# A change to a kernel

A Trainium2 kernel in raw Bass. Each change is traced through the code before it is run; then its result is given, and at the end why.

## The inputs

From the reference program:

~~~python
D_MODEL = 1024
BATCH = 1
SEQ = 256
DEPTH = 2
GRID_W = 64
CTX_LEN = 256
HEAD_DIM = 64
AXIS_DIM = HEAD_DIM // 2
ROPE_THETA = 10000.0
EPS = 1e-6
Q_BLOCK = 128
N_MOD = 6
GLA_HEADS = 4
GLA_DK = 64
GLA_DV = 128
GLA_GATE_RANK = 16
GLA_GATE_NORM = 16.0
GLA_CHUNK = 64
ATT_HEADS = 8
ATT_KV_HEADS = 2
SWA_HEADS = 16
SWA_KV_HEADS = 2
SWA_WINDOW = 128
MOE_GROUPS = 4
MOE_EXPERTS_PER_GROUP = 4
MOE_TOPK = 2
D_EXPERT = 256
EVEN_WIDTHS = (GLA_HEADS * GLA_DK, GLA_HEADS * GLA_DK, GLA_HEADS * GLA_DV, GLA_HEADS * GLA_DV,
               2 * GLA_GATE_RANK, ATT_HEADS * HEAD_DIM, ATT_KV_HEADS * HEAD_DIM, ATT_KV_HEADS * HEAD_DIM)
EVEN_IN = sum(EVEN_WIDTHS)
EVEN_MIX = GLA_HEADS * GLA_DV + ATT_HEADS * HEAD_DIM
ODD_Q = SWA_HEADS * HEAD_DIM
ODD_KV = SWA_KV_HEADS * HEAD_DIM
ODD_IN = ODD_Q + 2 * ODD_KV
ODD_MIX = ODD_Q
N_EVEN = (DEPTH + 1) // 2
N_ODD = DEPTH // 2
DEPTH_2 = 4
N_MIXERS = 4
RMS_EPS = 1e-6
NEG_INF = -1e30
TINY = 1e-30
A_HEADS = D_MODEL // HEAD_DIM
def setup_inputs(seed=0):
    out = dict(first_inputs(seed))
    for name, value in second_inputs(seed + 1).items():
        if name != "x":
            out[name + "_2"] = value
    return out
def setup_inputs(seed=0):
    import zlib
    import numpy as np
    out = dict(_drawn_inputs(seed))
    spreads = {}
    factors = {'norm_mix': 2.797,
     'gla_gate_b': 2.914,
     'gla_out_norm': 5.802,
     'att_q_norm': 8.0,
     'att_k_norm': 8.0,
     'swa_sink': 8.0,
     'swa_q_norm': 8.0,
     'swa_k_norm': 8.0,
     'router_group_b': 55.698,
     'router_expert_b': 18.489,
     'a_cmp_pos_k_2': 14.43,
     'b_sub_gain_2': 29.808,
     'norm_ffn': 3.551,
     'norm_post_2': 4.157}
    for name, (base, spread) in spreads.items():
        noise = np.random.default_rng([zlib.crc32(name.encode()), seed]).standard_normal(out[name].shape)
        drawn = base * np.exp(spread * noise) if base else spread * noise
        out[name] = jnp.asarray(drawn.astype(out[name].dtype))
    for name, factor in factors.items():
        out[name] = (out[name] * factor).astype(out[name].dtype)
    return out
~~~

## The kernel

This version passes the check below. Parts that the changes do not touch are left out, as marked.

~~~python
from contextlib import ExitStack
import numpy as np
import concourse.bass as bass
from concourse import mybir
F32 = mybir.dt.float32
F32R = mybir.dt.float32r
U32 = mybir.dt.uint32
ACT = mybir.ActivationFunctionType
ALU = mybir.AluOpType
AX = mybir.AxisListType
P = 128
S = 256
D = 1024
KT = D // P
LAT, CTX = 0, 1
NT = 2 * S // P
# ... lines 17 to 23 left out
HD = 64
QSCALE = HD ** -0.5
N_MOD = 6
# ... lines 27 to 37 stand in the diff
LAMBDA_INIT = 0.8 - 0.6 * float(np.exp(-0.3))
IN_BLOCKS = {2: 7, 3: 8, 4: 7, 5: 8}
# ... lines 40 to 54 left out
TILE_ORDER = tile_order(TILES)
# ... lines 56 to 59 left out
UNIT_ORDER = tile_order(UNITS)
# ... lines 61 to 67 left out
    at, out = 0, {}
# ... lines 69 to 72 left out
SMALL, N_SMALL = fields([
    ("cond", KT * 2), ("mod_b", 2 * 48), ("norm_mix", 2 * KT), ("norm_ffn", 2 * KT), ("norm_pre", 4 * KT),
    ("gate_b", 4), ("att_q", HD), ("att_k", HD), ("swa_q", HD), ("swa_k", HD), ("gla_norm", GLA_DV),
    ("sub_gain", 2 * HD), ("router_b", 2 * 20), ("sink", 16), ("lam", 4 * HD), ("pos_k", 16), ("pos_v", 16),
# ... lines 77 to 86 stand in the diff
    [("mod_early", 2 * MOD_EARLY), ("in0", 9 + 2 * MOD_BETWEEN), ("mod_late", 2 * (MOD_STEPS - MOD_EARLY - MOD_BETWEEN)), ("out0", 4),
     ("experts0", len(RING_CHUNKS)),
# ... lines 89 to 93 left out
def const_arrays():
    p = np.arange(P)
    t = np.arange(S).reshape(LT, P)
    k = np.arange(S)
    dist = t[:, :, None] - k[None, None, :]
    causal = np.where(dist >= 0, -dist, NEG)
    inv = (np.float32(10000.0) ** (-np.arange(0, 32, 2, dtype=np.float32) / np.float32(32))).astype(np.float32)
# ... lines 101 to 111 stand in the diff
    cd = t[:, :, None] - end[None, None, :]
    sl = np.array(alibi(16))
# ... lines 114 to 118 left out
    const = np.concatenate([np.eye(P), pack(causal), pack(rope), pick, pack(masks)], 1)
    before = (p[:, None] < p[None, :]).astype(np.float32)
# ... lines 121 to 151 left out
def host_layout(a):
# ... lines 153 to 186 left out
    for at in range(0, P, 32):
# ... lines 188 to 206 left out
    const, late, dilated = const_arrays()
# ... lines 208 to 212 left out
class Banks:
    def __init__(self, banks, full, free):
        self.banks, self.full, self.free = banks, full, free
        self.fills = self.drains = 0
    def take(self, pe):
        n = self.fills
        if n >= len(self.banks):
            pe.wait_ge(self.free, n - len(self.banks) + 1)
        self.fills += 1
        return self.banks[n % len(self.banks)]
    def drained(self, pe, fills=None):
        fills = self.fills if fills is None else fills
        if fills:
            pe.wait_ge(self.free, fills)
    def filled_bank(self, eng):
        self.drains += 1
        eng.wait_ge(self.full, self.drains)
        return self.banks[(self.drains - 1) % len(self.banks)]
class Seen:
    def __init__(self, eng):
        self.eng, self.count = eng, {}
    def next(self, semaphore, n=1):
        self.count[semaphore.name] = self.count.get(semaphore.name, 0) + n
        self.eng.wait_ge(semaphore, self.count[semaphore.name])
# ... lines 237 to 239 left out
def build_program(nc, d_x, d_ctx, d_w, d_small, d_post, d_const, d_late, d_dilated, d_out, layers=6):
    with ExitStack() as stack:
        def sb(name, *shape):
            return stack.enter_context(nc.sbuf_tensor(name, [P, *shape], F32))
        def sem(name):
            return stack.enter_context(nc.semaphore(name))
        def shared(dtype):
            return [nc.sbuf_tensor(f"{name}_{dtype.name}", [P, *shape], dtype)
                    for name, shape in (("x", (NT, D)), ("ring", (SLOTS, HALF)), ("hT", (KT * 2 * S,)),
                                        ("Z", (NT * 2336,)), ("mix", (NT, D)), ("arena", (8200,)))]
        bank = [stack.enter_context(nc.psum_tensor(f"bank{i}", [P, 512], F32)) for i in range(8)]
        with ExitStack() as zone:
            x, ring, hT_flat, Z, mix, arena = (zone.enter_context(t) for t in shared(F32))
# ... lines 253 to 259 stand in the diff
        scratch = sb("scratch", 1024)
        stat = sb("stat", 768)
# ... lines 262 to 283 left out
        def cn(name):
            lo, hi = CONST[name]
            return const[:, lo:hi]
# ... lines 287 to 293 stand in the diff
        band = late("band").rearrange("p (t k) -> p t k", t=LT)
        cmp_bias = late("cmp_bias").rearrange("p (t n) -> p t n", t=LT)
# ... lines 296 to 308 left out
        a_full, a_free = sem("a_full"), sem("a_free")
        s_full, s_free = sem("s_full"), sem("s_free")
        v_full, v_free = sem("v_full"), sem("v_free")
        masks_loaded = sem("masks_loaded")
# ... lines 313 to 319 left out
        sums_ready = sem("sums_ready")
# ... lines 321 to 326 left out
        x_ready = sem("x_ready")
        heads_ready = sem("heads_ready")
# ... lines 329 to 334 stand in the diff
        max_ready = sem("max_ready")
        probs_ready = sem("probs_ready")
# ... lines 337 to 340 left out
        pairs_full, pairs_free = sem("pairs_full"), sem("pairs_free")
# ... lines 342 to 358 left out
        dve_step = sem("dve_step")
# ... lines 360 to 375 left out
        A = Banks(bank[0:4], a_full, a_free)
        SC = Banks(bank[4:6], s_full, s_free)
        V = Banks(bank[6:8], v_full, v_free)
# ... lines 379 to 384 left out
        stick_sum = [arena[:, 5632 + 768 * b:6400 + 768 * b] for b in range(2)]
        stick_p = [hT_spare[:, 768 * b:768 * (b + 1)] for b in range(2)]
# ... lines 387 to 392 stand in the diff
        moe_at = {}
        zs = {0: Z[:, :].rearrange("p (t n) -> p t n", t=NT),
# ... lines 395 to 406 left out
        mod_rows_late = mix[:, 0:NT, 768:896]
        qT = ar(0, 1024).rearrange("p (f t) -> p f t", f=2)
# ... lines 409 to 414 stand in the diff
        kst = rows[:, 0:1024].rearrange("p (d f j k) -> p d f j k", d=2, f=2, j=2)
        state = rows[:, 1024:2048].rearrange("p (d f v) -> p d f v", d=2, f=2)
# ... lines 417 to 442 left out
        blk = [ar(4096 + 960 * b, 960).rearrange("p (l n) -> p l n", l=16) for b in range(2)]
# ... lines 444 to 462 left out
        head_ss = stat[:, 320:400]
# ... lines 464 to 504 left out
        def _(act):
            seen = Seen(act)
            def drain(*copies, func=ACT.Copy):
                b = A.filled_bank(act)
                for dst, src, scale, bias in copies:
                    f = func if bias is None else ACT.Identity
                    i = nc.scalar.activation(dst, src(b), f, scale=scale, bias=0.0 if bias is None else bias)
                i.then_inc(a_free, 1)
            mod_copies = [0]
            def mod_copy(rows, n=1):
                for _ in range(min(n, MOD_STEPS - mod_copies[0])):
                    mod_copies[0] += 1
                    act.wait_ge(mod_full, mod_copies[0])
                    nc.scalar.activation(rows, mod_bank[:, :].rearrange("p (j n) -> p j n", j=4), ACT.Copy).then_inc(mod_copied, 1)
            tables = [None]
            def log_exp():
                if tables[0] != "log_exp":
                    nc.scalar.preload_act_table_set("natural_log_exp_and_others")
                    tables[0] = "log_exp"
# ... lines 524 to 749 left out
            def first_layer(i):
# ... lines 751 to 786 left out
                def after(n, t):
                    whole["y", i, n, t] = A.drains
# ... lines 789 to 800 left out
                if i == 0:
# ... lines 802 to 806 left out
                    whole["gates2", 0] = A.drains
# ... lines 808 to 814 left out
                whole["gates2", i] = A.drains
                route_exps(i)
                chunk_high(STREAM["experts1"][0] + 1)
                grouped_experts()
            def gla():
# ... lines 820 to 846 stand in the diff
            def attention_heads(i):
                if i == 0:
                    q_features(aq, 4, NT, QSCALE)
                    for v in range(2):
                        drain((ak[:, v * 512:(v + 1) * 512], lambda b: b[:, :], 1.0, None))
                    for s in range(2):
                        keys = 512 if s == 0 else 256
                        n_u = LT * 8
                        for u in range(n_u + 2):
# ... lines 856 to 858 left out
                            if u < n_u:
                                seen.next(max_ready)
                                exp_probs(u, bank[2 + u % 4][:, 0:keys], p_ring[u % 3][:, 0:keys], s * 16 + u).then_inc(probs_ready, 1)
# ... lines 862 to 865 left out
                else:
                    for v in range(2):
                        drain((ak[:, v * 512:(v + 1) * 512], lambda b: b[:, :], 1.0, None))
                    q_features(aq, 8, LT, QSCALE)
                    n_u = LT * 16
                    for u in range(n_u + 2):
# ... lines 872 to 874 left out
                        if u < n_u:
                            seen.next(max_ready)
                            exp_probs(u, bank[2 + u % 4][:, :], p_ring[u % 3][:, 0:512], u, scale=head_rstd[:, root_of(u):root_of(u) + 1])
                            nc.scalar.activation(esink[:, u:u + 1], sm("sink")[:, u % 16:u % 16 + 1], ACT.Exp,
                                                 bias=nmax[:, u:u + 1]).then_inc(probs_ready, 1)
# ... lines 880 to 932 left out
            def sparse():
# ... lines 934 to 942 left out
                nc.scalar.activation(gates.rearrange("p (t n) -> p t n", t=LT), zs[2][:, :, 3584:3632], ACT.Exp,
                                     scale=-1.0).then_inc(cmp_out, 1)
# ... lines 945 to 1000 left out
                def head_sums(g):
                    act.wait_ge(head_values, g + 1)
                    for n in range(4):
                        at = slice(g % 2 * 512 + n * 2 * HD, g % 2 * 512 + (n + 1) * 2 * HD)
                        m = nc.scalar.activation(weighed[:, n * 2 * HD:(n + 1) * 2 * HD], mix[:, g // 2, at], ACT.Square,
                                                 accum_out=head_ss[:, 4 * g + n:4 * g + n + 1])
                    m.then_inc(sums_ready, 1)
# ... lines 1008 to 1059 left out
        def _(pe):
# ... lines 1061 to 1113 left out
            def mod_late(n):
                for _ in range(min(n, MOD_STEPS - mod_steps[0])):
                    mod_step(mod_rows_late)
# ... lines 1117 to 1216 left out
            def gate_row_products(i, T, which):
                for s in range(T // LT):
                    for h in range(2):
# ... lines 1220 to 1224 left out
                        m.then_inc(a_full, 1)
            def head_features(src, n_ft, T):
                per = 4 // T
                for j in range(n_ft // per):
                    b = A.take(pe)
                    for n in range(per):
                        for t in range(T):
                            i = nc.tensor.transpose(b[:, (n * T + t) * P:(n * T + t + 1) * P], src(t, j * per + n), ident)
                    i.then_inc(a_full, 1)
            def attend(n_u, score, turn, weigh, lag_events, lead=2, between=None, paired=False, turned=A, filler=DENSE, last=None,
# ... lines 1235 to 1238 left out
                for step in range(n_u + lead + 1):
# ... lines 1240 to 1256 left out
                    if step > lead:
                        turned.drained(pe, pT_at[step - lead - 1])
                        weigh(step - lead - 1)
            def turn_blocks(src, n, b):
                for j in range(n):
                    i = nc.tensor.transpose(b[:, j * P:(j + 1) * P], src[:, j * P:(j + 1) * P], ident)
# ... lines 1263 to 1280 stand in the diff
                        for f in range(2):
                            for odd in range(2):
                                r = slice(64 * odd, 64 * odd + 64)
                                o = (n * 2 + f) * P
                                i = nc.tensor.matmul(banks[odd][:, o:o + P], left(f)[r, keys], right(f)[r, queries],
                                                     start=True, stop=True)
                                if n == 1 and f == 1:
                                    i.then_inc(pairs_full, 1)
                for s in range(2):
                    at = [slice(s * S + j * P, s * S + (j + 1) * P) for j in range(2)]
# ... lines 1291 to 1339 stand in the diff
                                i = nc.tensor.matmul(b[:, h * P:(h + 1) * P], a[:, s, js, h, :],
                                                     z[:, 2 * s + js, 512 + h * P:512 + (h + 1) * P],
                                                     start=(s == CTX and h == 0 and js == 0), stop=(js == 1), skip_group_check=True)
# ... lines 1343 to 1345 left out
            def first_attention(i):
                if i == 0:
# ... lines 1348 to 1351 left out
                    A.drained(pe)
                    q4 = aq.rearrange("p (f t) -> p f t", f=4)
                    k4 = ak[:, 0:1024].rearrange("p (v t) -> p v t", v=2)
                    for s in range(2):
                        keys = 512 if s == 0 else 256
# ... lines 1357 to 1410 left out
            def ranks(i, T, n):
# ... lines 1412 to 1415 left out
                for d in range(1, T):
                    nc.tensor.matmul(b[:, n * d:n * T], dense[:, 0:P], picks[:, 0:n * (T - d)], start=False, stop=(d == T - 1),
                                     skip_group_check=True)
# ... lines 1419 to 1825 left out
            def stick():
# ... lines 1827 to 1838 left out
                def suffix(s):
                    seen.next(stick_soft)
                    for n in range(2):
                        b, soft = ST.banks[(2 * s + n) % 6], stick_sum[s % 2][:, 384 * n:384 * (n + 1)]
                        nc.tensor.matmul(b[:, 0:384], later_sum, soft, start=False, stop=False, skip_group_check=True)
                        nc.tensor.matmul(b[:, P:2 * P], whole_sum, soft[:, 2 * P:3 * P], start=False, stop=True,
                                         skip_group_check=True).then_inc(stick_summed, 1)
# ... lines 1846 to 1881 left out
        def _(dve):
            seen = Seen(dve)
            own = {}
            ve = nc.vector
            def signal(ins, semaphore):
                ins.then_inc(semaphore, 1)
                own[semaphore.name] = own.get(semaphore.name, 0) + 1
                return own[semaphore.name]
            def then(ins, semaphore=dve_step):
                dve.wait_ge(semaphore, signal(ins, semaphore))
# ... lines 1892 to 1933 left out
            def rows_low(t, name="project"):
                high, low = split_views(name, LT)
                for h in range(2):
                    at = (slice(None), slice(4 * h, 4 * h + 4), slice(t * P, (t + 1) * P))
                    dve.wait_ge(a_free, split_drains[features_split[0]])
# ... lines 1939 to 1941 left out
            def modulation(lo, hi, scaled):
# ... lines 1943 to 1945 left out
                for i, which in scaled:
                    col = 48 * i + (8, 32)[which]
# ... lines 1948 to 1950 left out
            def head_squares(src, H, d, at, last=False):
                then(ve.tensor_tensor(scratch2[:, 0:H * d], src, src, ALU.mult))
                then(ve.tensor_reduce(head_ss[:, at:at + H], scratch2[:, 0:H * d].rearrange("p (h d) -> p h d", h=H), AX.X, ALU.add),
                     sums_ready if last else dve_step)
# ... lines 1955 to 1960 left out
            def rotate(src, H, t, turned):
# ... lines 1962 to 1968 left out
                ve.tensor_tensor(x1, tmp[0], tmp[1], ALU.subtract)
                then(ve.tensor_tensor(x2, tmp[2], tmp[3], ALU.add))
# ... lines 1971 to 1978 stand in the diff
                    inv_root()
                scale_heads(z[:, t, 1536:2176], 10, HD, 10 * t)
                gain_heads(z[:, t, 1536:2048], 8, sm("att_q"))
                gain_heads(z[:, t, 2048:2176], 2, sm("att_k"))
                if t < LT:
                    rotate(z[:, t, 1536:2176], 10, t, mix[:, :, 0:512])
                n = twice(mix[:, t, 512:768], z[:, t, 2048:2176], 2)
                if t == NT - 1:
                    signal(n, heads_ready)
            def heads_second(first):
# ... lines 1989 to 1995 left out
                dve.wait_ge(a_free, whole["k", 1])
# ... lines 1997 to 2009 left out
                for half in range(2):
                    at = slice(512 * half, 512 * (half + 1))
                    for t in range(LT):
                        dve.wait_ge(a_free, whole["q", 1, half, t])
# ... lines 2014 to 2021 left out
                        dve.wait_ge(heads_ready if t == LT - 1 else dve_step, signal(m, heads_ready if t == LT - 1 else dve_step))
                    for t in range(LT):
# ... lines 2024 to 2029 stand in the diff
                        at = slice((2 * d + f) * 512, (2 * d + f + 1) * 512)
# ... lines 2031 to 2042 stand in the diff
                            n = ve.tensor_tensor_scan(cum[:, d, f, s, 1:S + 1], X[0][:, lo:lo + S], X[1][:, lo:lo + S], 0.0,
                                                      ALU.add, ALU.subtract)
                then(n)
                def halves(v, m):
                    w = v.rearrange("p g (b two m) -> p g b two m", two=2, m=m)
# ... lines 2048 to 2091 stand in the diff
                        signal(n, pairs_free)
                dve.wait_ge(pairs_free, own["pairs_free"])
                decayed(0)
# ... lines 2095 to 2125 stand in the diff
                    then(ve.tensor_copy(mix[:, t, 0:512], b[:, :]), v_free)
                    head_squares(mix[:, t, 0:512], 4, GLA_DV, 4 * t, t == NT - 1)
# ... lines 2128 to 2134 left out
            def attention_first():
                for s in range(2):
                    keys = 512 if s == 0 else 256
# ... lines 2138 to 2197 left out
            def routing(i, T):
                L = route[:, 0:20 * T].rearrange("p (t n) -> p t n", t=T)
                gl, el = L[:, :, 0:4], L[:, :, 4:20]
# ... lines 2201 to 2211 left out
                bias = sm("router_b")[:, 20 * i:20 * i + 20]
# ... lines 2213 to 2748 left out
        def _(pool):
# ... lines 2750 to 2805 left out
            if layers > 1:
                pool.wait_ge(gla_done, 1)
                pool.dma_start(phase[:, 0:N_LATE], d_late).then_inc(late_loaded, 16)
                pool.wait_ge(late_loaded, 16)
                nc.gpsimd.tensor_copy(earlier[:, :], late("before")).then_inc(earlier_ready, 1)
# ... lines 2811 to 2822 left out
            for i in range(2, layers):
# ... lines 2824 to 2837 left out
                if i == 2 and layers > 4:
                    pool.dma_start(rows[:, 0:N_DILATED], d_dilated).then_inc(dilated_loaded, 16)
        @block.sync
        def _(sp):
            n_early = SMALL["lam"][0]
# ... lines 2843 to 2855 stand in the diff
                                 post_row[:, :].unsqueeze(1).broadcast_to([P, TILES, D])).then_inc(sent_cleared, 16)
                slot = tenancy[n][0]
                if n >= SLOTS:
                    sp.wait_ge(*tenancy[n - SLOTS][1:])
                at = n if n < STREAM["experts0"][1] else n + AFTER_TILES if n < STREAM["experts1"][1] else n + AFTER_UNITS
                sp.dma_start(ring[:, slot, :], d_w[at]).then_inc(slot_full[slot], 16)
            def tile_loads():
                first = STREAM["experts0"][0]
                spare = {}
                def load_part(c):
                    part, j = TILE_ORDER[c]
                    if c >= M_SLOTS:
                        sp.wait_ge(tile_used, c - M_SLOTS + 1)
                    elif c < SLOTS:
                        sp.wait_ge(*tenancy[first + c - SLOTS][1:])
# ... lines 2871 to 2876 left out
                    sp.dma_start(tile_raw(c), src).then_inc(tile_full(c)[0], 16)
                def load_x(j):
                    if j < TILES:
                        if j >= 2:
                            sp.wait_ge(xt_full, 2 * (j - 1))
                        sp.dma_start(sent_x[j % 2], sent[j * P:(j + 1) * P, :]).then_inc(sent_loaded[j % 2], 16)
                for c in range(SLOTS):
                    load_part(c)
                sp.wait_ge(rows_sent, 16 * 2 * NT)
                sp.wait_ge(places_ready, 2)
# ... lines 2887 to 2897 left out
            def unit_loads():
# ... lines 2899 to 2901 left out
                def load_part(c):
                    part, u = UNIT_ORDER[c]
# ... lines 2904 to 2957 left out
~~~

## The check

Each version is built for the chip and then run in the instruction-level simulator with its race detector on. The run must end, and the outputs must be finite and agree with the reference within bounds. A version can fail by a data race, a semaphore race, a deadlock, NaN or inf, wrong values, a read of memory that it has not written, or a refusal by the build. The simulator fills memory that was never written with NaN and refuses most reads of bytes that still belong to an earlier tile. The race detector takes semaphore waits and drains, with what follows from them, as order. Queue order serves between TensorE's matmuls and transposes, except in the row-tile case below; on another engine it does not order a compute instruction's write after an earlier compute instruction's read, whatever the distance. It also counts as data races, when nothing orders them, two engines on one PSUM bank and 32-partition quadrant, reads included; two matmuls from different row tiles of one tiling mode into one bank and quadrant; and two Pool instructions in which different Q7 cores both read or both write the same 16 partitions, the cores being counted from each operand's start partition. A wait on an engine's compute instruction covers its earlier compute instructions. Most reads of SBUF or PSUM bytes last written under another tensor's name are refused, padding included.

## Change 1, to the kernel above

~~~diff
--- before.py
+++ after.py
@@ -27,11 +27,15 @@
 MOD_STEPS = 2 * N_MOD * D // 512
 MOD_EARLY = 2 * D // 512
 MOD_BETWEEN = 4
-MOD_GATES, MOD_START, MOD_LEVEL = 1, 2, 2
+MOD_GATES, MOD_START = 1, 2
+MOD_LEVELS = [1, 2, 2, 2, 2, 2, 2, 0]
 GLA_H, GLA_DK, GLA_DV = 4, 64, 128
 GLA_GATE_NORM = 16.0
 GATE_RANK = 16
-LEVELS = [128, 64, 32, 16, 8, 4, 2, 1]
+LEVELS = [64, 32, 16, 8, 4, 2, 1, 128]
+MASKED = [m for m in LEVELS if m < 64]
+PLAIN = [n for n, m in enumerate(LEVELS) if m >= 64]
+N_MASKS = len(MASKED) * P
 NE, NG, EPG = 16, 4, 4
 FE = 256
 CMP_N, CMP_L, CMP_ST = (S - 32) // 16 + 1, 32, 16
@@ -77,10 +81,10 @@
     ("router_w", 2 * KT * 20), ("lr_w", KT * 32), ("gl_w", KT * 48), ("gate_w", 2 * 256),
     ("w2_k", 2 * 128), ("w2_v", 2 * 64)])
 CONST, N_CONST = fields([("ident", P), ("causal", LT * S), ("rope", LT * 64), ("pick", 2),
-                         ("gla_masks", 2 * 7 * P)])
+                         ("gla_masks", N_MASKS)])
 LATE, N_LATE = fields([("band", LT * 512), ("cmp_bias", LT * 16 * CMP_N), ("cmp_valid", LT * CMP_N),
                        ("before", P), ("one", 1), ("iota", P), ("e128", NE), ("e15", NE), ("spare", 8), ("fold32", 20), ("fold64", 48)])
-PHASE = max(2 * 7 * P, N_LATE)
+PHASE = max(N_MASKS, N_LATE)
 DILATED, N_DILATED = fields([("dilated", 3 * LT * S), ("earlier_keys", P), ("later_sum", P), ("whole_sum", P),
                               ("dilated_q", 6)])
 STREAM, N_LOADS = fields(
@@ -101,11 +105,10 @@
     row, col = (np.arange(S) // 64).astype(np.float32), (np.arange(S) % 64).astype(np.float32)
     ang = np.stack([row[:, None] * inv, col[:, None] * inv], 1)
     rope = np.stack([np.cos(ang), np.sin(ang)], 1).reshape(LT, P, 64)
-    masks = np.zeros((2, 7, P, P))
-    for n, m in enumerate(LEVELS[1:]):
+    masks = np.zeros((len(MASKED), P, P))
+    for n, m in enumerate(MASKED):
         blk, right = p // (2 * m), (p // m) % 2
-        fwd = (blk[:, None] == blk[None, :]) & (right[:, None] == 0) & (right[None, :] == 1)
-        masks[0, n], masks[1, n] = fwd, fwd.T
+        masks[n] = (blk[:, None] == blk[None, :]) & (right[:, None] != right[None, :])
     band = np.zeros((LT, P, 512))
     band[:, :, :S] = np.where(np.abs(dist) <= 128, 0.0, NEG)
     end = CMP_ST * np.arange(CMP_N) + CMP_L - 1
@@ -253,7 +256,7 @@
         x_r, ring_low, hT_r, Z_r, mix_r, arena_r = (stack.enter_context(t) for t in shared(F32R))
         ring_high = stack.enter_context(nc.sbuf_tensor("ring_high", [P, SLOTS, HALF], F32R))
         rows = sb("rows", 2 * D)
-        const = sb("const", N_CONST - 2 * 7 * P)
+        const = sb("const", N_CONST - N_MASKS)
         phase = sb("phase", PHASE)
         small = sb("small", N_SMALL)
         post_row = sb("post_row", D)
@@ -287,7 +290,7 @@
         ident = cn("ident")
         causal = cn("causal").rearrange("p (t k) -> p t k", t=LT)
         rope = cn("rope").rearrange("p (t c a f) -> p t c a f", t=LT, c=2, a=2)
-        gla_masks = phase[:, 0:2 * 7 * P].rearrange("p (d l t) -> p d l t", d=2, l=7).bitcast(U32)
+        gla_masks = phase[:, 0:N_MASKS].rearrange("p (l t) -> p l t", t=P).bitcast(U32)
         def late(name):
             lo, hi = LATE[name]
             return phase[:, lo:hi]
@@ -329,6 +332,8 @@
         mix_ready = sem("mix_ready")
         z_act_ready = sem("z_act_ready")
         gate_in, gate_soft = sem("gate_in"), sem("gate_soft")
+        carry_full, carry_free = sem("carry_full"), sem("carry_free")
+        heads_squared = sem("heads_squared")
         expo_in, expo_out = sem("expo_in"), sem("expo_out")
         level_ready = sem("level_ready")
         gla_done = sem("gla_done")
@@ -387,6 +392,12 @@
         def root_of(u):
             return Q_ROOTS + 16 * (u % 16 // 8) + 8 * (u // 16) + u % 8
         G = Banks(bank[0:4], pairs_full, pairs_free)
+        CARRY = Banks(bank[6:8], carry_full, carry_free)
+        def pair_bank(eng, fill):
+            eng.wait_ge(pairs_full, fill + 1)
+            return bank[fill % 4]
+        def level_fill(n, s, odd):
+            return 4 + 4 * n + 2 * s + odd
         whole = {}
         split_drains = []
         tenancy = []
@@ -409,6 +420,7 @@
         kT = ar(1024, 1024).rearrange("p (f t) -> p f t", f=2)
         cum = ar(2048, 2056).rearrange("p (d f s t) -> p d f s t", d=2, f=2, s=2)
         X = [ar(4104 + 2048 * b, 2048) for b in range(2)]
+        X_carry = hT_flat[:, 2048:4096]
         lrT = rows[:, 0:512]
         att_same = hT_flat[:, 0:2048].rearrange("p (s j h t) -> p s j h t", s=2, j=2, h=4)
         att_other = hT_flat[:, 2048:4096].rearrange("p (s j h t) -> p s j h t", s=2, j=2, h=4)
@@ -820,27 +832,62 @@
                 for dst, scale in ((qT, QSCALE), (kT, 1.0)):
                     for f in range(2):
                         drain((dst[:, f, :], lambda b: b[:, :], scale, None))
+                log_exp()
+                for d in range(2):
+                    part = X[1][:, 1024 * d:1024 * (d + 1)]
+                    seen.next(gate_in)
+                    nc.scalar.activation(part, part, ACT.Exp).then_inc(gate_soft, 1)
+                    seen.next(gate_soft, 1 + d)
+                    nc.scalar.activation(part, part, ACT.Ln, bias=1.0).then_inc(gate_soft, 1)
                 mod_copy(mod_rows_late, MOD_GATES)
-                seen.next(gate_in)
-                log_exp()
-                nc.scalar.activation(X[1], X[1], ACT.Exp).then_inc(gate_soft, 1)
-                seen.next(gate_soft)
-                nc.scalar.activation(X[1], X[1], ACT.Ln, bias=1.0).then_inc(gate_soft, 1)
-                mod_copy(mod_rows_late)
-                for n in range(len(LEVELS) + 1):
+                act.wait_ge(a_free, whole["z", 0])
+                for t in range(NT):
+                    nc.scalar.activation(mix[:, t, 0:640], zs[0][:, t, 1536:2176], ACT.Square).then_inc(heads_squared, 1)
+                def exponent(xl):
                     seen.next(expo_in)
-                    nc.scalar.activation(X[n % 2], X[n % 2], ACT.Exp, scale=1.0 / GLA_GATE_NORM).then_inc(expo_out, 1)
-                    if n == 0:
-                        mod_copy(mod_rows_late, MOD_START - 1)
-                    if n >= 2:
-                        mod_copy(mod_rows_late, MOD_LEVEL)
-                for d in range(2):
-                    drain((kst[:, d].rearrange("p f j k -> p (f j k)"), lambda b: b[:, :], 1.0, None))
-                for d in range(2):
-                    drain(*[(state[64 * o:64 * o + 64, d].rearrange("p f (o v) -> p f o v", o=2)[:, :, o, :],
-                             lambda b, o=o: b[64 * o:64 * o + 64, :].rearrange("p (f o v) -> p f o v", f=2, o=2)[:, :, o, :], 1.0, None)
-                            for o in range(2)])
-                act.wait_ge(a_free, whole["z", 0])
+                    nc.scalar.activation(xl, xl, ACT.Exp, scale=1.0 / GLA_GATE_NORM).then_inc(expo_out, 1)
+                def quads(v):
+                    return v.rearrange("p (j h t) -> p j h t", j=2, h=2)
+                def near_pairs():
+                    for s in range(2):
+                        for odd in range(2):
+                            b = pair_bank(act, level_fill(0, s, odd))
+                            for o in range(2):
+                                keys, queries = slice(64 * o, 64 * o + 64), slice(64 - 64 * o, 128 - 64 * o)
+                                i = nc.scalar.activation(att_same[keys, s, :, odd::2, queries], quads(b[:, :])[keys, :, :, queries], ACT.Copy)
+                            i.then_inc(pairs_free, 1)
+                def far_pairs():
+                    for s in range(2):
+                        for odd in range(2):
+                            b = pair_bank(act, level_fill(len(LEVELS) - 1, s, odd))
+                            nc.scalar.activation(att_other[:, s, :, odd::2, :], quads(b[:, :]), ACT.Copy).then_inc(pairs_free, 1)
+                def carry_keys():
+                    for d in range(2):
+                        b = CARRY.filled_bank(act)
+                        nc.scalar.activation(kst[:, d].rearrange("p f j k -> p (f j k)"), b[:, :], ACT.Copy).then_inc(carry_free, 1)
+                def carry_state():
+                    for d in range(2):
+                        b = CARRY.filled_bank(act)
+                        for o in range(2):
+                            i = nc.scalar.activation(
+                                state[64 * o:64 * o + 64, d].rearrange("p f (o v) -> p f o v", o=2)[:, :, o, :],
+                                b[64 * o:64 * o + 64, :].rearrange("p (f o v) -> p f o v", f=2, o=2)[:, :, o, :], ACT.Copy)
+                        i.then_inc(carry_free, 1)
+                exponent(X[0])
+                mod_copy(mod_rows_late, 1)
+                exponent(X[1])
+                exponent(X_carry)
+                near_pairs()
+                mod_copy(mod_rows_late, MOD_START - 1)
+                exponent(X[0])
+                carry_keys()
+                mod_copy(mod_rows_late, MOD_LEVELS[0])
+                carry_state()
+                mod_copy(mod_rows_late, MOD_LEVELS[1])
+                for n in range(3, len(LEVELS)):
+                    exponent(X[n % 2])
+                    mod_copy(mod_rows_late, MOD_LEVELS[n - 1])
+                far_pairs()
                 for t in range(NT):
                     i = silu(zs[0][:, t, 1024:1536], zs[0][:, t, 1024:1536])
                 i.then_inc(z_act_ready, 1)
@@ -1263,18 +1310,19 @@
                 return i
             def gla():
                 z = zs[0]
-                for col in (0, 256):
-                    head_features(lambda t, f: z[:, t, col + f * P:col + (f + 1) * P], 2, NT)
-                A.drained(pe)
                 seen.next(mod_ready)
                 gw = sm("gate_w", "p (d n) -> p d n", d=2)
-                for d in range(2):
-                    if d == 1:
-                        mod_late(MOD_GATES)
+                def gate_products(d):
                     for f in range(2):
                         b = V.take(pe)
                         nc.tensor.matmul(b[:, :], gw[:, d, f * P:(f + 1) * P], lrT, start=True,
                                          stop=True).then_inc(v_full, 1)
+                gate_products(0)
+                for col in (0, 256):
+                    head_features(lambda t, f: z[:, t, col + f * P:col + (f + 1) * P], 2, NT)
+                gate_products(1)
+                mod_late(MOD_GATES)
+                A.drained(pe)
                 def pair_products(blocks):
                     banks = [G.take(pe) for _ in range(2)]
                     for n, (left, right, keys, queries) in enumerate(blocks):
@@ -1291,49 +1339,54 @@
                     pair_products([(lambda f: kT[:, f, :], lambda f: qT[:, f, :], sl, sl) for sl in at])
                 mod_late(MOD_START)
                 tile = [slice(0, P), slice(P, S)]
-                for n, m in enumerate(LEVELS):
+                def level(n):
                     seen.next(level_ready)
-                    xl = X[n % 2].rearrange("p (d f s t) -> p d f s t", d=2, f=2, s=2)
-                    def src(d, s):
-                        return lambda f: xl[:, d, f, s, :]
-                    if m == P:
-                        for s in range(2):
-                            pair_products([(src(d, s), src(d, s), tile[d], tile[1 - d]) for d in range(2)])
-                        continue
+                    if n in PLAIN or n - 1 in PLAIN:
+                        G.drained(pe)
+                    xl = X[n % 2].rearrange("p (w f s t) -> p w f s t", w=2, f=2, s=2)
+                    far = LEVELS[n] == P
+                    for s in range(2):
+                        pair_products([(lambda f: xl[:, 0, f, s, :], lambda f: xl[:, 1, f, s, :], tile[j], tile[1 - j if far else j])
+                                       for j in range(2)])
+                xi = X_carry.rearrange("p (w f t) -> p w f t", w=4, f=2)
+                def carried():
+                    seen.next(level_ready)
                     for d in range(2):
-                        for s in range(2):
-                            pair_products([(src(d, s), src(d, s), tile[j], tile[j]) for j in range(2)])
-                            if s == 1:
-                                mod_late(1)
+                        b = CARRY.take(pe)
+                        for f in range(2):
+                            for j in range(2):
+                                o = (f * 2 + j) * P
+                                i = nc.tensor.transpose(b[:, o:o + P], xi[:, d, f, j * P:(j + 1) * P], ident)
+                        i.then_inc(carry_full, 1)
+                    mod_late(MOD_LEVELS[1] - 1)
+                    for d in range(2):
+                        b = CARRY.take(pe)
+                        for f in range(2):
+                            for j in range(2):
+                                i = nc.tensor.matmul(b[:, f * 256:(f + 1) * 256], kst[:, d, f, j, :],
+                                                     z[:, 2 + j, 512 + f * 256:512 + (f + 1) * 256], start=(j == 0), stop=(j == 1))
+                        i.then_inc(carry_full, 1)
+                    mod_late(1)
+                    CARRY.drained(pe)
+                    out = [V.take(pe) for _ in range(2)]
+                    for j in range(2):
+                        for f in range(2):
+                            for d in range(2):
+                                nc.tensor.matmul(out[j][:, f * 256:(f + 1) * 256], xi[:, 2 + d, f, j * P:(j + 1) * P], state[:, d, f, :],
+                                                 start=(f == 0 and d == 0), stop=False, skip_group_check=True)
+                    return out
+                for n in range(len(LEVELS)):
+                    level(n)
+                    if n == 1:
+                        V.drained(pe)
+                        out = carried()
+                    else:
+                        mod_late(MOD_LEVELS[n])
                 mod_turn(mod_rows_late).then_inc(mod_turned, 1)
-                G.drained(pe)
-                seen.next(level_ready)
-                xi = X[len(LEVELS) % 2].rearrange("p (w f t) -> p w f t", w=4, f=2)
-                for d in range(2):
-                    b = A.take(pe)
-                    for f in range(2):
-                        for j in range(2):
-                            o = (f * 2 + j) * P
-                            i = nc.tensor.transpose(b[:, o:o + P], xi[:, d, f, j * P:(j + 1) * P], ident)
-                    i.then_inc(a_full, 1)
-                A.drained(pe)
-                for d in range(2):
-                    b = A.take(pe)
-                    for f in range(2):
-                        for j in range(2):
-                            i = nc.tensor.matmul(b[:, f * 256:(f + 1) * 256], kst[:, d, f, j, :],
-                                                 z[:, 2 + j, 512 + f * 256:512 + (f + 1) * 256], start=(j == 0), stop=(j == 1))
-                    i.then_inc(a_full, 1)
-                A.drained(pe)
-                V.drained(pe)
                 for s in range(2):
+                    G.drained(pe, G.fills - 2 * (1 - s))
                     for j in range(2):
-                        b = V.take(pe)
-                        if s == LAT:
-                            for f in range(2):
-                                for d in range(2):
-                                    nc.tensor.matmul(b[:, f * 256:(f + 1) * 256], xi[:, 2 + d, f, j * P:(j + 1) * P], state[:, d, f, :],
-                                                     start=(f == 0 and d == 0), stop=False, skip_group_check=True)
+                        b = out[j] if s == LAT else V.take(pe)
                         for h in range(GLA_H):
                             for js in range(2):
                                 a = att_same if js == j else att_other
@@ -1971,8 +2024,10 @@
             def twice(dst, src, H):
                 return ve.tensor_copy(dst.rearrange("p (h two d) -> p h two d", h=H, two=2),
                                       src.rearrange("p (h d) -> p h d", h=H).unsqueeze(2).broadcast_to([P, H, 2, HD]))
-            def heads_first_squares(t):
-                head_squares(zs[0][:, t, 1536:2176], 10, HD, 10 * t, t == NT - 1)
+            def head_sums(t):
+                dve.wait_ge(heads_squared, t + 1)
+                i = ve.tensor_reduce(head_ss[:, 10 * t:10 * t + 10], mix[:, t, 0:640].rearrange("p (h d) -> p h d", h=10), AX.X, ALU.add)
+                then(i, sums_ready if t == NT - 1 else dve_step)
             def heads_first(t):
                 z = zs[0]
                 if t == 0:
@@ -2024,6 +2079,7 @@
                         head_squares(z[:, t, at], 8, HD, Q_ROOTS + 16 * half + 8 * t, t == LT - 1)
             def gla():
                 dve.wait_ge(small_loaded, 32)
+                then(ve.memset(rows[:, 1024:2048], 0.0))
                 for d in range(2):
                     for f in range(2):
                         b = vbank()
@@ -2031,12 +2087,11 @@
                         bias = sm("gate_b")[:, 2 * d + f:2 * d + f + 1]
                         ve.tensor_scalar(X[0][:, at], b[:, :], bias, 0.0, ALU.add, ALU.min)
                         then(ve.tensor_scalar(X[1][:, at], b[:, :], bias, None, ALU.add), v_free)
-                        ve.scalar_tensor_tensor(X[1][:, at], X[0][:, at], 2.0, X[1][:, at], ALU.mult, ALU.subtract)
-                signal(ve.memset(cum[:, :, :, :, 0:1].rearrange("p d f s t -> p (d f s) t"), 0.0), gate_in)
-                ve.memset(rows[:, 1024:2048], 0.0)
-                dve.wait_ge(gate_in, own["gate_in"])
-                seen.next(gate_soft, 2)
+                        n = ve.scalar_tensor_tensor(X[1][:, at], X[0][:, at], 2.0, X[1][:, at], ALU.mult, ALU.subtract)
+                    signal(n, gate_in)
+                then(ve.memset(cum[:, :, :, :, 0:1].rearrange("p d f s t -> p (d f s) t"), 0.0))
                 for d in range(2):
+                    seen.next(gate_soft, 2)
                     for f in range(2):
                         for s in range(2):
                             lo = (2 * d + f) * 512 + s * S
@@ -2048,44 +2103,52 @@
                     return w[:, :, :, 0, :], w[:, :, :, 1, :]
                 def exponents(n):
                     m = LEVELS[n]
-                    xl = X[n % 2].rearrange("p (d g t) -> p d g t", d=2, g=4)
+                    xl = X[n % 2].rearrange("p (w g t) -> p w g t", w=2, g=4)
                     for d in range(2):
                         c = cum[:, d].rearrange("p f s t -> p (f s) t")
                         mid = c[:, :, m:S + 1:2 * m]
                         mid = mid.unsqueeze(3).broadcast_to([P, 4, S // (2 * m), m])
                         el, er = halves(c[:, :, 1 - d:S + 1 - d], m)
-                        ol, orr = halves(xl[:, d], m)
-                        ve.tensor_tensor(ol, mid, el, ALU.subtract)
-                        i = ve.tensor_tensor(orr, er, mid, ALU.subtract)
+                        ve.tensor_tensor(halves(xl[:, d], m)[0], mid, el, ALU.subtract)
+                        i = ve.tensor_tensor(halves(xl[:, 1 - d], m)[1], er, mid, ALU.subtract)
                     signal(i, expo_in)
                 def decayed(n):
-                    m = LEVELS[n]
-                    xl = X[n % 2].rearrange("p (d g t) -> p d g t", d=2, g=4)
-                    q, k = (v.rearrange("p f (s t) -> p (f s) t", s=2) for v in (qT, kT))
                     seen.next(expo_out)
-                    for d in range(2):
-                        ol, orr = halves(xl[:, d], m)
-                        left, right = (k, q) if d == 0 else (q, k)
-                        ve.tensor_tensor(ol, ol, halves(left, m)[0], ALU.mult)
-                        i = ve.tensor_tensor(orr, orr, halves(right, m)[1], ALU.mult)
+                    ve.tensor_tensor(X[n % 2][:, 0:1024], X[n % 2][:, 0:1024], kT.rearrange("p f t -> p (f t)"), ALU.mult)
+                    signal(ve.tensor_tensor(X[n % 2][:, 1024:2048], X[n % 2][:, 1024:2048], qT.rearrange("p f t -> p (f t)"), ALU.mult),
+                           level_ready)
+                xi = X_carry.rearrange("p (w f t) -> p w f t", w=4, f=2)
+                def carry_exponents():
+                    for w, (d, s) in enumerate(((0, CTX), (1, CTX), (0, LAT), (1, LAT))):
+                        c = cum[:, d, :, s, :]
+                        el = c[:, :, 1 - d:S + 1 - d]
+                        if w in (0, 3):
+                            i = ve.tensor_tensor(xi[:, w], c[:, :, S:S + 1].broadcast_to([P, 2, S]), el, ALU.subtract)
+                        else:
+                            i = ve.tensor_copy(xi[:, w], el)
+                    signal(i, expo_in)
+                def carry_decayed():
+                    seen.next(expo_out)
+                    for w in range(4):
+                        by = kT[:, :, S:2 * S] if w < 2 else qT[:, :, 0:S]
+                        i = ve.tensor_tensor(xi[:, w], xi[:, w], by, ALU.mult)
                     signal(i, level_ready)
                 def quads(v):
                     return v.rearrange("p (j h t) -> p j h t", j=2, h=2)
-                def take_pairs(n, d):
+                def take_pairs(n):
+                    mask = gla_masks[:, MASKED.index(LEVELS[n])].unsqueeze(1).unsqueeze(1).broadcast_to([P, 2, 2, P])
                     for s in range(2):
                         for odd in range(2):
-                            b = G.filled_bank(dve)
-                            if n == 0:
-                                signal(ve.tensor_copy(att_other[:, s, :, odd::2, :], quads(b[:, :])), pairs_free)
-                            else:
-                                mask = gla_masks[:, d, n - 1].unsqueeze(1).unsqueeze(1).broadcast_to([P, 2, 2, P])
-                                signal(ve.copy_predicated(att_same[:, s, :, odd::2, :], mask, quads(b[:, :])), pairs_free)
+                            b = pair_bank(dve, level_fill(n, s, odd))
+                            i = ve.copy_predicated(att_same[:, s, :, odd::2, :], mask, quads(b[:, :]))
+                            signal(i, pairs_free)
+                    return i
                 dve.wait_ge(masks_loaded, 16)
                 dve.wait_ge(a_free, whole["z", 0])
                 exponents(0)
                 for s in range(2):
                     for odd in range(2):
-                        b = G.filled_bank(dve)
+                        b = pair_bank(dve, 2 * s + odd)
                         for j in range(2):
                             n = ve.scalar_tensor_tensor(att_same[:, s, j, odd::2, :], quads(b[:, :])[:, j], 2.0,
                                                         ident.unsqueeze(1).broadcast_to([P, 2, P]), ALU.mult, ALU.mult)
@@ -2095,31 +2158,21 @@
                 for n in range(len(LEVELS)):
                     if n + 1 < len(LEVELS):
                         exponents(n + 1)
-                    else:
-                        xi = X[len(LEVELS) % 2].rearrange("p (w f t) -> p w f t", w=4, f=2)
-                        for w, (d, s) in enumerate(((0, CTX), (1, CTX), (0, LAT), (1, LAT))):
-                            c = cum[:, d, :, s, :]
-                            el = c[:, :, 1 - d:S + 1 - d]
-                            if w in (0, 3):
-                                i = ve.tensor_tensor(xi[:, w], c[:, :, S:S + 1].broadcast_to([P, 2, S]), el, ALU.subtract)
-                            else:
-                                i = ve.tensor_copy(xi[:, w], el)
-                        signal(i, expo_in)
-                    take_pairs(n, 0)
+                    if n == 0:
+                        carry_exponents()
+                    if n in (1, 2):
+                        for t in range(2 * n - 2, 2 * n):
+                            head_sums(t)
+                    if 3 <= n < 6:
+                        heads_first(n - 3)
+                    if n not in PLAIN:
+                        take_pairs(n)
                     if n + 1 < len(LEVELS):
                         decayed(n + 1)
-                    if n > 0:
-                        take_pairs(n, 1)
-                    if n < NT:
-                        heads_first_squares(n)
-                    else:
-                        heads_first(n - NT)
-                seen.next(expo_out)
-                for w in range(4):
-                    by = kT[:, :, S:2 * S] if w < 2 else qT[:, :, 0:S]
-                    i = ve.tensor_tensor(xi[:, w], xi[:, w], by, ALU.mult)
-                signal(i, level_ready)
+                    if n == 1:
+                        carry_decayed()
                 signal(ve.memset(head_ss[:, 0:1], 0.0), gla_done)
+                heads_first(3)
                 modulation(4 * MOD_EARLY, 4 * MOD_STEPS, [(0, 1), (1, 0), (1, 1)])
                 for t in range(NT):
                     b = vbank()
@@ -2843,13 +2896,13 @@
             sp.dma_start(small[:, 0:n_early], d_small[:, 0:n_early]).then_inc(small_loaded, 16)
             sp.dma_start(x[:, 0:LT, :], d_x.rearrange("(t p) n -> p t n", p=P)).then_inc(x_loaded, 16)
             sp.dma_start(x[:, LT:NT, :], d_ctx.rearrange("(t p) n -> p t n", p=P)).then_inc(x_loaded, 16)
-            n_res = N_CONST - 2 * 7 * P
+            n_res = N_CONST - N_MASKS
             sp.dma_start(const[:, :], d_const[:, 0:n_res]).then_inc(const_loaded, 16)
             def load(n):
                 if n == STREAM["in0"][0] + SLOTS:
                     sp.dma_start(small[:, n_early:], d_small[:, n_early:]).then_inc(small_loaded, 16)
                 if n == STREAM["mod_late"][0]:
-                    sp.dma_start(phase[:, 0:2 * 7 * P], d_const[:, n_res:N_CONST]).then_inc(masks_loaded, 16)
+                    sp.dma_start(phase[:, 0:N_MASKS], d_const[:, n_res:N_CONST]).then_inc(masks_loaded, 16)
                 if n == STREAM["out0"][0] + SLOTS:
                     sp.wait_ge(post_cleared, 1)
                     sp.dma_start(sent.rearrange("(j p) n -> p j n", p=P),
~~~

### Trace

1. Diff in order.
   - Constants: `LEVELS` becomes 64,32,16,8,4,2,1,128. `MASKED` has six entries (32 to 1), `PLAIN` = [0, 7], `N_MASKS` = 768 columns, and `MOD_LEVELS` is added.
   - Field sizes, `PHASE` and host masks: one symmetric mask per level. The `const`, `gla_masks` and mask DMA sizes follow.
   - Semaphores: `carry_full`, `carry_free`, `heads_squared`. New `CARRY` on banks 6 and 7, plus `pair_bank` and `level_fill`.
   - `X_carry` = `hT_flat[:, 2048:4096]`, the same bytes as `att_other`.
   - ACT `gla`: gate softplus in two halves, squares into `mix`, exponents, `near_pairs`, `carry_keys`, `carry_state`, `far_pairs`.
   - PE `gla`: gate products reordered, `level(n)`, `carried()`, drains of `G`.
   - DVE: `head_sums`, gate loop, `exponents`/`decayed` on a key half and a query half, `carry_exponents`, `carry_decayed`, `take_pairs`, new loop body.
   - SP: mask DMA size.

2. Masks. `masks` has shape (6,128,128), so 768 columns. `gla_masks` is indexed by `MASKED.index(LEVELS[n])`, 0 to 5 for n = 1 to 6. `N_CONST - N_MASKS` is used alike in `const` and in `n_res`. Sizes agree.

3. Level arithmetic. For d=0, left positions go to w=0 and right positions to w=1. For d=1, left goes to w=1 and right to w=0. So w=0 multiplies `kT` and w=1 multiplies `qT`, flattened f then t, 1024 columns each. Key-left/query-right is the forward pair and the reverse is the backward pair, as the symmetric mask selects. For m=64, `mid` takes columns 64 and 192, two blocks as broadcast. Values are consistent.

4. Pair counts. Diagonal fills are 0 to 3, level n uses fills 4+4n to 7+4n, and the total is 36. Level 0 calls `G.drained(pe)`, waiting for `pairs_free` ≥ 4. Level 1 waits for ≥ 8, which needs all four increments of `near_pairs`. Level 7 waits for ≥ 32. The handover of `pairs_free` between DVE and ACT is therefore fenced, and no wait there can be met by the wrong engine's increments.

5. Does ACT's `near_pairs` write `att_same` against DVE's diagonal writes? It waits for `pairs_full` ≥ 5, and fill 4 follows the PE wait for `pairs_free` ≥ 4, which DVE raised after its diagonal writes. Level 1's `copy_predicated` follows fills that needed `pairs_free` ≥ 8. Ordered both ways.

6. `X_carry` against `att_other`: `far_pairs` waits for the level 7 fills. PE issues those after `carried()`, and matmuls complete in program order, as the Trainium skill's TensorE page states. The overwrite of PE's operand there is covered.

7. Exponent counts, by hand.
   - DVE raises `expo_in`: `exponents(0)` = 1, `exponents(1)` = 2, `carry_exponents` = 3 (iteration 0), `exponents(2)` = 4 (iteration 1).
   - ACT answers in its own order: `exponent(X[0])` = 1, `exponent(X[1])` = 2, `exponent(X_carry)` = 3, then `near_pairs()`, `mod_copy`, `exponent(X[0])` = 4.
   - DVE waits by `seen.next(expo_out)`: `decayed(0)` for 1, `decayed(1)` for 2. In iteration 1 the text is `decayed(n + 1)` followed by `if n == 1: carry_decayed()`. So `decayed(2)` waits for 3 and `carry_decayed()` for 4.
   - Value 3 is the completion of the `X_carry` exponent. `decayed(2)` rewrites `X[0]`, whose exponent is number 4.

8. Is `decayed(2)` ordered after exponent 4 by something else? Before it in iteration 1 stand `exponents(2)`, `head_sums(0)`, `head_sums(1)` (`heads_squared` 1 and 2, raised long before) and `take_pairs(1)`. The last waits for `pairs_full` up to 12. Those fills need `pairs_free` ≥ 8, the end of `near_pairs`. On ACT, `exponent(X[0])` comes after `near_pairs`, so nothing carries its completion to DVE. ACT reads and writes `X[0]` in place while DVE multiplies the same `X[0]`, with no edge.

9. The same shift on `level_ready`. DVE raises: `decayed(0)` 1, `decayed(1)` 2, `decayed(2)` 3, `carry_decayed` 4. PE waits: `level(0)` 1, `level(1)` 2, `carried()` 3, `level(2)` 4. So `carried()` starts its transposes of `xi` on the increment of `decayed(2)`, while `carry_decayed` still has to multiply `xi[:, w]` in place, w = 0 to 3. PE reads and DVE writes of `X_carry` are unordered.

10. Another place, earlier in time: `exponents(2)` writes `X[0]`, which `level(0)` reads as matmul operands. In the loop, the reuse was guarded by `take_pairs` of the level before. Level 0 is in `PLAIN`, so DVE skips `take_pairs(0)`. Its last wait before `exponents(2)` is `expo_out` ≥ 2. Can that imply level 0 is done? ACT's `exponent(X[1])` needs `expo_in` 2 and one `mod_copy`. The latter is the second late step, which PE issues in `mod_late(MOD_START)` before `level(0)`. Nothing on that chain passes through level 0's fills, so this write against PE's read is unordered too.

11. Does a hang come before this? PE level 0 needs `level_ready` 1 and `pairs_free` 4, both given. `near_pairs` needs fills 4 to 7, given by level 0, and level 1 then sees 8. `carried()` needs carry copies that ACT gives after its fourth exponent, whose `expo_in` 4 DVE raised at the start of iteration 1. The mod steps between them alternate with the ACT copies. No cycle is visible.

12. Other new accesses: `near_pairs` starts at partition 0 or 64, legal for ACT reading PSUM. `CARRY` and `V` share banks 6 and 7: `V.drained` precedes `carried()` and `CARRY.drained` precedes `V.take`, so the bank use closes.

13. Weighing: steps 8 to 10 give three pairs of accesses, on `X[0]` twice and on `X_carry`, with no semaphore path. They hold on any schedule as missing order, and the earliest is `exponents(2)` against level 0's matmuls. Wrong values or stale operands would be only the consequence. The forecast is that the race detector reports a data race in the GLA level loop.

Verdict before the run: it fails with a data race (chance of passing: 3 in 100).

### Result

The version failed with a data race.

~~~text
RaceCondition: Single-core race (core 0)
WRITE(arena_float32) without proper synchronization with prior op READ(arena_float32) which is PE instruction #685, but this WRITE is only synchronized with PE instructions through #672.
Prior Instruction I-3718 :  PE Matmult wait:S[pairs_free]>=2 out=[dt.float32@bank0_set:[[512, 128], [1, 128]]] in=[dt.float32@arena_float32_set+5128:[[8200, 64], [1, 128]], dt.float32@arena_float32_set+4104:[[8200, 64], [1, 128]]] start_tensor_calc=True stop_tensor_calc=True tile_size=(64, 128) tile_position=(0, 0) 
Current Instruction I-12205 : DVE TensorTensor out=[dt.float32@arena_float32_set+4104:[[8200, 128], [32, 32], [1, 16]]] in=[dt.float32@arena_float32_set+2064:[[8200, 128], [257, 4], [32, 8], [0, 16]], dt.float32@arena_float32_set+2049:[[8200, 128], [257, 4], [32, 8], [1, 16]]] op=AluOpType.subtract 
~~~

## Trying a fix

Step 10 found the reported pair: DVE I-12205 is `exponents(2)` writing `X[0]` at arena +4104, and PE #685 (I-3718) is a level 0 matmul reading it, while DVE is synchronized only through #672. Steps 7 to 9 found the swapped counts, mended too: `carry_decayed()` must precede `decayed(2)`.

~~~diff
--- before.py
+++ after.py
@@ -2157,4 +2157,6 @@
                 decayed(0)
                 for n in range(len(LEVELS)):
+                    if n == 1:
+                        dve.wait_ge(pairs_full, level_fill(0, 1, 1) + 1)
                     if n + 1 < len(LEVELS):
                         exponents(n + 1)
@@ -2168,8 +2170,8 @@
                     if n not in PLAIN:
                         take_pairs(n)
+                    if n == 1:
+                        carry_decayed()
                     if n + 1 < len(LEVELS):
                         decayed(n + 1)
-                    if n == 1:
-                        carry_decayed()
                 signal(ve.memset(head_ss[:, 0:1], 0.0), gla_done)
                 heads_first(3)
~~~

The wait for `pairs_full` ≥ 8 puts all level 0 matmuls before `exponents(2)`. With the swap, `expo_out` 3 and `level_ready` 3 belong to `X_carry` and 4 to level 2, as ACT and PE count. Level 0 needs only `level_ready` 1, `pairs_free` 4 and the mod steps before it, so no cycle arises. The remaining risk is a hidden fault in left-out lines, such as another user of `mix`; a pass is likelier than not. Chance of passing: 79 in 100.

The patched version passed the check.

The pass confirms that level 0's reads now precede `exponents(2)` and that the reordered waits run to the end; the swap was not tested alone, and the patched version was not run on a chip. The patch cures the race and keeps the change. It gives up the overlap of `exponents(2)` with level 0's matmuls. The two `head_sums` of iteration 1 could stand before the new wait, since they touch no `X` buffer.

## Why change 1 failed

The deciding rule is the check's: a write needs a path of waits from another engine's earlier read. Before the change, `take_pairs(0, 0)` gave it through `G.filled_bank(dve)`. For the second fault, a counting wait is met by whichever increment comes next, so each engine's order must agree. A chip is exposed too: the Trainium skill's architecture page calls unsynchronised concurrent access to the same memory a real hazard. Whether values go wrong there was not run.

The trace in hindsight. The forecast was right. Step 10 decided it, with the exact write and read and the skipped `take_pairs(0)`, and it holds on recount.

The second fault, of steps 7 to 9, was not reported: the run stopped at the earlier pair, so its effect alone was not seen. Its counts hold on recount.

Step 11 rests partly on mod steps whose definition is left out. The patched version, whose waits stand in another order, ran to its end; the unpatched one was not run past the race.

To carry over. When a change moves a bank's drain from one engine to another, check whether the old drain's wait also protected the reuse of the matmul's SBUF operand buffer, and recount the shared counting semaphores in each engine's own program order.
